# A change to a kernel

A Trainium2 kernel in raw Bass. Each change is traced through the code before it is run; then its result is given, and at the end why.

## The inputs

From the reference program:

~~~python
D_MODEL = 1024
BATCH = 1
SEQ = 512
DEPTH = 2
DEC_BATCH = 1
DEC_SEQ = 32
PAST_LEN = 256
CHUNK = 64
Q_BLOCK = 128
N_MEM = 256
MEM_HEADS = 4
MEM_HEAD = D_MODEL // MEM_HEADS
MEM_SCALE = MEM_HEAD ** -0.5
RG_WIDTH = D_MODEL // 4
RG_BLOCKS = 4
RG_BLOCK = RG_WIDTH // RG_BLOCKS
CONV_W = 4
LRU_C = 8.0
RW_HEADS = 4
RW_HEAD = 64
RW_WIDTH = RW_HEADS * RW_HEAD
RW_DECAY_LORA = 32
RW_A_LORA = 32
RW_G_LORA = 64
RW_IN = 3 * RW_WIDTH + RW_DECAY_LORA + RW_A_LORA + RW_G_LORA
RW_SPLITS = [RW_WIDTH, 2 * RW_WIDTH, 3 * RW_WIDTH, 3 * RW_WIDTH + RW_DECAY_LORA,
             3 * RW_WIDTH + RW_DECAY_LORA + RW_A_LORA]
GN_EPS = 64e-5
L2_EPS = 1e-12
MLA_HEADS = 8
QK_NOPE = 64
QK_ROPE = 32
V_HEAD = 64
Q_LORA = 256
KV_LORA = 128
MLA_IN = Q_LORA + KV_LORA + QK_ROPE
MLA_WIDTH = MLA_HEADS * V_HEAD
MLA_SCALE = (QK_NOPE + QK_ROPE) ** -0.5
ROPE_BASE = 10000.0
MIX_IN = 2 * RG_WIDTH + RW_IN + MLA_IN
MIX_SPLITS = [RG_WIDTH, 2 * RG_WIDTH, 2 * RG_WIDTH + RW_IN]
EPS = 1e-6
~~~

The reference program's inputs, by name, type and shape:

~~~text
x_prompt: float32 [1, 512, 1024]
x_sample: float32 [1, 32, 1024]
state_rg_conv: float32 [2, 1, 3, 256]
state_rg_h: float32 [2, 1, 256]
state_rw_shift: float32 [2, 1, 896]
state_rw_wkv: float32 [2, 1, 4, 64, 64]
cache_mla_ckv: float32 [2, 1, 256, 128]
cache_mla_krope: float32 [2, 1, 256, 32]
cache_mem_k: float32 [2, 1, 256, 4, 256]
cache_mem_v: float32 [2, 1, 256, 4, 256]
mem_prompt: float32 [1, 256, 1024]
norm_mix: float32 [2, 1024]
w_in: float32 [2, 1024, 1824]
rg_conv_w: float32 [2, 4, 256]
rg_conv_b: float32 [2, 256]
rg_wa: float32 [2, 4, 64, 64]
rg_ba: float32 [2, 256]
rg_wx: float32 [2, 4, 64, 64]
rg_bx: float32 [2, 256]
rg_lambda: float32 [2, 256]
rw_mu: float32 [2, 896]
rw_w0: float32 [2, 256]
rw_w2: float32 [2, 32, 256]
rw_a0: float32 [2, 256]
rw_a2: float32 [2, 32, 256]
rw_g2: float32 [2, 64, 256]
rw_k_k: float32 [2, 256]
rw_k_a: float32 [2, 256]
rw_r_k: float32 [2, 4, 64]
rw_gn_w: float32 [2, 256]
rw_gn_b: float32 [2, 256]
mla_q_norm: float32 [2, 256]
mla_kv_norm: float32 [2, 128]
mla_w_uq: float32 [2, 256, 8, 96]
mla_w_uk: float32 [2, 128, 8, 64]
mla_w_uv: float32 [2, 128, 8, 64]
w_out: float32 [2, 1024, 1024]
norm_mem: float32 [2, 1024]
norm_mem_kv: float32 [2, 1024]
mem_w_q: float32 [2, 1024, 4, 256]
mem_w_k: float32 [2, 1024, 4, 256]
mem_w_v: float32 [2, 1024, 4, 256]
mem_w_o: float32 [2, 4, 256, 1024]
norm_ffn: float32 [2, 1024]
ffn_w1: float32 [2, 1024, 4096]
ffn_w2: float32 [2, 4096, 1024]
norm_final: float32 [1024]
~~~

## The kernel

This version passes the check below. Parts that the changes do not touch are left out, as marked.

~~~python
import numpy as np
import concourse.bass as bass
from concourse import mybir
from contextlib import ExitStack
DEPTH, SEQ, DEC, PAST, D = 2, 512, 32, 256, 1024
T = SEQ + DEC
HALF = T // 2
KT = D // 128
MEM, MHEADS = 256, 4
RG_COLS, CONV = 2, 4
RGW = (CONV - 1) + SEQ + (CONV - 1) + DEC
XCW = RGW - (CONV - 1)
# ... lines 13 to 15 left out
CH = 64
# ... lines 17 to 20 left out
HEADS, NOPE, ROPE = 8, 64, 32
# ... lines 22 to 24 left out
KEYS = T + PAST
# ... lines 26 to 50 left out
for _name, _w in (("ident", 128), ("ones", 128), ("bones", 128), ("mask2", 256), ("lev", 7 * CH),
                  ("id64", CH), ("cos", T), ("sin", T), ("reset", FR), ("maskk", SEQ), ("g_final", 8)):
# ... lines 53 to 55 left out
IN = ["x6", "g0", "g1", "x2", "x3", "x0", "x1", "gate0", "gate1", "cq0", "cq1", "ckv", "x4", "x5", "kr"]
# ... lines 57 to 71 left out
def evac_value(layer, tile):
    eng = EVAC_ENGINE[STREAM[tile][0]]
    return eng, layer * EVAC_PER_LAYER[eng] + sum(
        EVAC_ENGINE[t[0]] == eng and t in EVACUATED for t in STREAM[:tile + 1])
OUTS = [("y_out", (128, 8, T)), ("last_out", (DEPTH, 128, 30)), ("wkv_out", (DEPTH, 128, 2, 2, 64)),
# ... lines 77 to 88 stand in the diff
    MEM_STEPS += [("score", _u), ("turn", _u - 1) if _u else ("", 0),
                  ("weigh", 4 * (_h - 1) + _b) if _h and _b < 4 else ("", 0)] + [("", 0)] * (_b == 4)
MEM_STEPS += [("turn", len(MUNITS) - 1)] + [("weigh", 4 * MHEADS - 4 + _i) for _i in range(4)]
DIVIDES = {_i + 2: _n for _i, (_kind, _n) in enumerate(MEM_STEPS) if _kind == "score"}
def chunks_of(g):
    return (0, 1) if g < NG - 1 else (0,)
LANES = [list(range(0, NG - 1, 2)), [NG - 1] + list(range(1, NG - 1, 2))]
def lane_of(g):
    return int(g in LANES[1])
def _rec_steps():
    lanes = []
    for groups in LANES:
        lane = []
        for g in groups:
            lane += [("tokens", g, 0), ("score_l", g, 0), ("score_m", g, 0), ("merge", g, 0)]
            for b in range(1, LEVELS):
                lane += [("cross", g, b), ("merge", g, b)]
            lane += [("solve", g, 0), ("blocks", g, 0)] + [("state", g, c) for c in chunks_of(g)]
        lanes.append(lane)
    alone = len(lanes[1]) - len(lanes[0]) - 3
    lanes[1], first = lanes[1][alone:], lanes[1][:alone]
    slots = [("factor", 0, i) for i in range(FACTOR_STEPS)] + first
    for pair in zip(*lanes):
        slots += pair
    return slots + lanes[1][-3:], FACTOR_STEPS + alone
# ... lines 114 to 120 stand in the diff
    for i in range(len(REC_STEPS)):
        order += "r"
        if i < FACTOR_STEPS:
            order += ("", "aaa", "aaa", "a", "a")[i]
# ... lines 125 to 130 left out
    return order + "a" * (ATT_STEPS - order.count("a"))
TURNS = _turns()
PER_LAYER = {
# ... lines 134 to 139 left out
    "decay_cum": 1, "decay_exp": 1, "factors": 1,
    "tok_T": NG, "tok_out": NG, "score_l": NG, "score_l_out": NG, "score_m": NG, "score_m_out": NG,
    "cross": (LEVELS - 1) * NG, "cross_out": (LEVELS - 1) * NG, "merge": LEVELS * NG, "merge_out": LEVELS * NG,
    "mv": NG, "mv_out": NG, "solve": NG, "solve_out": NG, "blocks": NG, "blocks_out": NG,
# ... lines 144 to 151 stand in the diff
}
def build(nc, wall, lw_d, vec_d, cst_d, x_d, mem_d, mks_d, mvs_d, outs):
    F32, F32R = mybir.dt.float32, mybir.dt.float32r
    ALU = mybir.AluOpType
# ... lines 156 to 158 left out
    with ctx:
# ... lines 160 to 166 left out
        def carve(at, limit, **shapes):
            got = []
            for name, shape in shapes.items():
                col[name] = at
                got.append(place(name, at, (128,) + shape, F32)[(slice(None),) * (len(shape) + 1)])
# ... lines 172 to 176 left out
        xT, hT, ring, lw, vec, derv, cst, rs, stat, last_rows, mrs = carve(
            0, ARENA, xT=(8, T), hT=(8, T), ring=(RING, 8, 128), lw=(NLW,), vec=(DEPTH, NV), derv=(DEPTH, 12),
# ... lines 179 to 185 left out
        xs, kk, cq, ckv, kr, rg, gate, raw, ell, bneg, aq, ak, aP, aPT = carve(
# ... lines 187 to 199 left out
        S, = carve(col["end"], MIX, S=(3, 2, CH))
# ... lines 201 to 204 left out
        LG, MG, XX, P, TK, BK = ([a, b] for a, b in zip(ctx0, ctx1))
# ... lines 206 to 216 left out
        PS = ctx.enter_context(nc.psum_tensor("PS", [128, 8 * 512], F32))
        def C(name, a, b, rows=slice(0, 128)):
            return cst[rows, CST[name] + a:CST[name] + b]
        def V(l, name, i=0):
            return vec[:, l, VEC[name] + i:VEC[name] + i + 1]
        def W(name, a, b, rows=slice(0, 128)):
            return lw[rows, LW[name] + a:LW[name] + b]
        def bc(ap, n):
            return ap.unsqueeze(1).to_broadcast([ap.shape[0], n, ap.shape[-1]])
        def plain(ap):
            return ap.bitcast(F32)
        def pair(ap, n=2):
            return ap.rearrange("p (a b) -> p a b", a=n)
        ident, ones, bones = (C(n, 0, 128) for n in ("ident", "ones", "bones"))
        rows_of = [slice(0, 64), slice(64, 128)]
# ... lines 232 to 237 left out
        def bank(i, a=0, b=512):
            return PS[:, i * 512 + a:i * 512 + b]
# ... lines 240 to 253 left out
        before = dict(sq_ready=8, sq_added=7, rms_sum=1, rms_rstd=1)
        def at(l, name, i=1):
            return before.get(name, 0) + l * PER_LAYER[name] + i
        def tile_no(l, st, i=0):
            return l * NT + TILE[(st, i)]
        def wait_tile(e, l, st, i):
            e.wait_ge(pe_done, tile_no(l, st, i) + 1)
        def wait_evac(e, l, st, i):
# ... lines 262 to 290 stand in the diff
            mine = [step for step in REC_STEPS if step[0] == kind]
# ... lines 292 to 297 stand in the diff
            left = list(programs)
            while left:
                left = [p for p in left if next(p, "end") != "end"]
        def values_bank(l, i):
# ... lines 302 to 306 left out
        def _(e):
# ... lines 308 to 320 left out
            for k in range(8):
                e.wait_ge(y_ready, k + 1)
                e.dma_start(outs["y_out"][:, k, :], hT[:, k, :]).then_inc(stored["y"], 16)
            e.wait_ge(stored["y"], 16 * 8)
        @block.gpsimd
        def _(e):
# ... lines 327 to 336 left out
            for l in range(DEPTH):
# ... lines 338 to 345 left out
                e.tensor_copy(pair(last_rows[:, 26:30]), rh[:, :, SEQ - 1:T:DEC]).then_inc(s["rows_kept"], 1)
                for c, a in ((0, SEQ), (3, RGW - 3)):
                    e.tensor_copy(pair(last_rows[:, 14:26])[:, :, c:c + 3], rg[:, :, a:a + 3])
                wait_evac(e, l, "in", IN.index("x5"))
# ... lines 350 to 359 left out
                e.wait_ge(s["state_out"], at(l, "state_out", nth("state", NG - 1)))
# ... lines 361 to 387 left out
        def _(e):
            def mm(out, a, b, start=True, stop=True):
                return e.matmul(out, lhsT=a, rhs=b, start=start, stop=stop)
# ... lines 391 to 401 left out
            def beside_in(l, i):
                if i == 0:
                    rms(3 * l)
                elif i in (2, 3):
# ... lines 406 to 412 left out
                    rows = slice(32 * m, 32 * m + 32)
# ... lines 414 to 444 left out
            def dense_steps(l, st, group=None, h_from=0):
                for i in range(*((0, {"in": N_IN}.get(st, 8)) if group is None else (8 * group, 8 * group + 8))):
# ... lines 447 to 482 left out
                    if (st, i) == ("out", 1) and l == 0:
                        e.wait_ge(msq_added, 7)
                        mm(bank(6, 0, MEM), ones, msq[:, 0, :]).then_inc(mem_sum, 1)
# ... lines 486 to 490 left out
            for l in range(DEPTH):
                dense(l, "in", h_from=0)
                def part(out, a, b, start=True):
                    return e.matmul(out, lhsT=a, rhs=b, start=start, stop=True, skip_group_check=True)
                def tokens(g):
                    x, n = lane_of(g), 64 * len(chunks_of(g))
                    cols = slice(GRP * g, GRP * g + n)
                    e.wait_ge(s["factors"], at(l, "factors"))
                    i = LANES[x].index(g)
                    if i:
                        p = LANES[x][i - 1]
                        e.wait_ge(s["y_out"], at(l, "y_out", nth("state", p, chunks_of(p)[-1])))
                    for t in range(2):
                        e.transpose(bank(2 * x, 128 * t, 128 * t + 128)[0:n, :], xs[:, 4 + t, cols], ident)
                        e.transpose(bank(2 * x, 256 + 128 * t, 384 + 128 * t)[0:n, :], afr[:, 0, t, cols], ident)
                        e.transpose(bank(2 * x + 1, 128 * t, 128 * t + 128)[0:n, :], be[:, t, cols], ident)
                        last = e.transpose(bank(2 * x + 1, 256 + 128 * t, 384 + 128 * t)[0:n, :], ke[:, t, cols],
                                           ident)
                    last.then_inc(s["tok_T"], 1)
                def quads(g):
                    return [(h, c) for h, c in ((0, 0), (1, 1), (0, 1), (1, 0)) if c in chunks_of(g)]
                def score_l(g):
                    x = lane_of(g)
                    e.wait_ge(s["tok_out"], at(l, "tok_out", nth("tokens", g)))
                    for t in range(2):
                        for h, c in quads(g):
                            f = frames(g, c)
                            part(bank(2 * x + h, 128 * t, 128 * t + 128)[rows_of[c], :], bf[rows_of[h], t, f],
                                 afr[rows_of[h], :, t, f])
# ... lines 520 to 526 stand in the diff
                    x = lane_of(g)
                    e.wait_ge(s["score_l_out"], at(l, "score_l_out", nth("score_l", g)))
                    for t in range(2):
                        for h, c in quads(g):
                            f = frames(g, c)
                            last = part(bank(2 * x + h, 128 * t, 128 * t + 128)[rows_of[c], :], kf[rows_of[h], t, f],
                                        afr[rows_of[h], :, t, f])
                    last.then_inc(s["score_m"], 1)
# ... lines 535 to 571 stand in the diff
                    x = lane_of(g)
                    e.wait_ge(s["merge_out"], at(l, "merge_out", nth("merge", g, LEVELS - 1)))
                    e.wait_ge(s["mv_out"], at(l, "mv_out", nth("solve", g)))
                    for t in range(2):
                        for h in range(2):
                            for c in chunks_of(g):
                                r, v = rows_of[c], 2 * t + h
                                last = part(bank(2 * x, 128 * v, 128 * v + 128)[r, :], XX[x][r, 1, 2 * h + t, :],
                                            TK[x][r, 1:3, 64 * v:64 * v + 64])
                    last.then_inc(s["solve"], 1)
                def blocks(g):
                    x = lane_of(g)
                    e.wait_ge(s["solve_out"], at(l, "solve_out", nth("solve", g)))
                    WY = TK[x][:, 1:3, :].rearrange("p a (b n) -> p (a b) n", b=2)
                    for t in range(2):
                        for i, (h, c) in enumerate(quads(g)):
                            r, v, w = rows_of[c], 2 * t + h, 2 * h + t
                            o = bank(2 * x + c)[rows_of[h], :]
                            tok = [m[r, 64 * v:64 * v + 64] for m in (TK[x][:, 0, :], BK[x][:, 0, :], BK[x][:, 1, :])]
                            V, B, Ke = tok
                            part(o[:, 128 + 64 * t:192 + 64 * t], Ke, V, t == 0)
                            part(o[:, 64 * t:64 * t + 64], WY[r, v, 0:64], B, False)
                            part(o[:, 256 + 64 * t:320 + 64 * t], WY[r, v, 0:64], LG[x][r, w, 64:128], False)
                            part(o[:, 384 + 64 * t:448 + 64 * t], V, MG[x][r, w, 64:128], False)
                        for h, c in quads(g):
                            r, v, w = rows_of[c], 2 * t + h, 2 * h + t
# ... lines 598 to 602 left out
                def state(g, c):
                    x, n = lane_of(g), 2 * g + c
                    e.wait_ge(s["blocks_out"], at(l, "blocks_out", nth("blocks", g)))
                    if 0 < n < NCH - 1:
                        e.wait_ge(s["state_out"], at(l, "state_out", nth("state", (n - 1) // 2, (n - 1) % 2)))
# ... lines 608 to 616 left out
                def recurrence():
                    for kind, g, b in REC_STEPS:
# ... lines 619 to 624 left out
                        elif kind == "cross":
                            cross(g, b)
# ... lines 627 to 634 left out
                        yield
                    yield from group_norm()
                def group_norm():
# ... lines 638 to 640 left out
                    yield
# ... lines 642 to 644 left out
                    yield
                    e.wait_ge(s["gn_rstd"], at(l, "gn_rstd"))
                    for t in range(2):
                        last = halves(Q(t), W("low", 128 * t, 128 * t + 128, rows_of[1]), xs[64:128, 6, 0:T])
                    last.then_inc(s["g_out"], 1)
                    yield
                def project(n):
# ... lines 652 to 675 stand in the diff
                        nk = 128 * b + 128
                        mm(o[:, 0:nk], aq[0:MKD, h % 2, 128 * b:128 * b + 128],
                           ak[0:MKD, h % 2, 0:nk]).then_inc(s["a_score"], 1)
                    else:
                        mm(o[0:DEC, 0:KEYS - SEQ], aq[0:QKD, h % 2, SEQ:T],
                           ak[0:QKD, h % 2, SEQ:KEYS]).then_inc(s["a_score"], 1)
                def turn(u):
                    h, b = UNITS[u]
                    e.wait_ge(s["a_norm"], at(l, "a_norm", u + 1))
                    if u:
                        e.wait_ge(s["a_T_out"], at(l, "a_T_out", u))
                    if b < 4:
                        for j in range(b + 1):
                            last = e.transpose(bank(6, 128 * j, 128 * j + 128),
                                               aP[:, u % 2, 128 * j:128 * j + 128], ident)
                    else:
                        e.transpose(bank(6, 0, DEC)[0:DEC, :], aP[0:DEC, u % 2, 0:DEC], ident[0:DEC, 0:DEC])
                        for j in range(2):
                            last = e.transpose(bank(6, 128 * j + 128, 128 * j + 128 + DEC),
                                               aP[0:DEC, u % 2, DEC + 128 * j:DEC + 128 * j + 128],
                                               ident[0:DEC, 0:DEC])
                    last.then_inc(s["a_T"], 1)
# ... lines 698 to 713 stand in the diff
                                      aPT[:, u % 2, 128 * j + 128:128 * j + 128 + DEC], False, j == 1)
# ... lines 715 to 732 stand in the diff
                    yield
# ... lines 734 to 740 stand in the diff
                    src = ckv[:, 128 * n:128 * n + (128 if n < 4 else DEC)] if n < 5 else \
                        W("ckv", 128 * (n - 5), 128 * (n - 4))
                    wait_bank(e, l, ("v", n))
                    mm(bank(bank_of(("v", n)))[0:src.shape[-1], :], src, W("uv", 0, 512)).then_inc(s["v_mm"], 1)
# ... lines 745 to 750 left out
                def attention_mem():
                    for kind, n in MEM_STEPS:
                        if kind == "score":
# ... lines 754 to 761 left out
                            m = 128 if b < 4 else DEC
                            keys = mkp if b < 4 else mks
                            for j in range(2):
                                last = mm(bank(4 + u % 2, 0, MEM)[0:m, :], mq[:, 2 * h + j, 128 * b:128 * b + m],
# ... lines 766 to 796 left out
        def _(e):
            steps = 0
            def act(out, in_, f, **kw):
                return e.activation(out, in_, f, **kw)
# ... lines 801 to 805 left out
            def split(n):
# ... lines 807 to 809 left out
                act(wH[:, n % SPLIT], ring[:, n % RING], ACT.Copy).then_inc(w_hi, 1)
# ... lines 811 to 824 left out
            def scaled_hi(l, gain, k):
                act(hH[:, k, :], xT[:, k, :], ACT.Copy, scale=V(l, gain, k)).then_inc(s["h_hi"], 1)
            def mixed_hi(src, k):
                act(hH[:, k, :], src[:, k, :], ACT.Copy).then_inc(s["h_hi"], 1)
# ... lines 829 to 837 left out
            for l in range(DEPTH):
                for i in range(N_IN):
# ... lines 840 to 888 left out
                    elif i == 12:
                        wait_evac(e, l, "in", IN.index("ckv"))
                        act(lat_sq[:, 0:2, :], cq, ACT.Square)
                        act(lat_sq[:, 2, :], ckv, ACT.Square).then_inc(s["lat_sq"], 1)
# ... lines 893 to 897 left out
                def decays():
                    e.wait_ge(s["decay_cum"], at(l, "decay_cum"))
                    act(decay.rearrange("p n t -> p t n"),
                        Lc.rearrange("p t (n i) -> p t n i", i=CH)[:, :, :, CH - 1], ACT.Exp, scale=-1.0)
# ... lines 902 to 905 left out
                def tokens_out(g):
                    x, r = lane_of(g), live(g)
                    e.wait_ge(s["tok_T"], at(l, "tok_T", nth("tokens", g)))
                    act(TK[x][r, 0:2, :], pair(bank(2 * x))[r], ACT.Copy)
                    act(BK[x][r], pair(bank(2 * x + 1))[r], ACT.Copy).then_inc(s["tok_out"], 1)
# ... lines 911 to 922 stand in the diff
                    act(TK[x][r, 1:3, :], pair(bank(2 * x))[r], ACT.Copy).then_inc(s["solve_out"], 1)
                def recurrence():
                    for kind, g, b in REC_STEPS:
                        if kind == "factor" and b == 2:
# ... lines 927 to 933 left out
                        yield
                    yield from group_norm()
                def group_norm():
                    e.wait_ge(s["gn_mean"], at(l, "gn_mean"))
                    act(ell[:, :, 0:T], yrw[:, :, 0:T], ACT.Square).then_inc(s["gn_sq"], 1)
                    yield
# ... lines 940 to 944 left out
                    yield
                    yield
                    e.wait_ge(stored["wkv"], 32 * (l + 1))
                    split(tile_no(l, "out", 0))
                    split(tile_no(l, "out", 1))
                    yield
                def nope_out(n):
# ... lines 952 to 958 stand in the diff
                def keys_out(n):
# ... lines 960 to 967 stand in the diff
                    h, b = UNITS[u]
                    e.wait_ge(s["a_T"], at(l, "a_T", u + 1))
                    if b < 4:
                        last = act(aPT[:, u % 2, 0:128 * b + 128], bank(6, 0, 128 * b + 128), ACT.Copy)
                    else:
                        act(aPT[0:DEC, u % 2, 0:DEC], bank(6, 0, DEC)[0:DEC, :], ACT.Copy)
                        last = act(pair(aPT[:, u % 2, 128:384])[:, :, 0:DEC],
                                   pair(bank(6, 128, 384))[:, :, 0:DEC], ACT.Copy)
                    last.then_inc(s["a_T_out"], 1)
                def head_out(u):
                    h, b = UNITS[u]
# ... lines 979 to 1010 stand in the diff
                    if j == 5:
                        e.wait_ge(s["rg_done"], at(l, "rg_done"))
                    n = DEC if j == 4 else 128
                    e.wait_ge(s["v_mm"], at(l, "v_mm", j + 1))
                    act(values(j)[0:n, :], bank(bank_of(("v", j)))[0:n, :], ACT.Copy).then_inc(s["v_out"], 1)
# ... lines 1016 to 1018 left out
                e.wait_ge(s["a_o"], at(l, "a_o", 40))
                for k in range(8):
                    mixed_hi(hT if k >= 2 else rgo, k)
                for i in range(8):
# ... lines 1023 to 1033 left out
                    if i == 5:
                        e.wait_ge(s["mem_scaled"], at(l, "mem_scaled"))
                        act(memH[:, :, :], mem32, ACT.Copy).then_inc(s["mem_hi"], 1)
                    wait_evac(e, l, "out", i)
                    square(3 * l + 1, i)
                for st in ("mk", "mv"):
                    for i in range(8):
# ... lines 1041 to 1050 left out
                        if st == "mk":
                            act(mkp[:, i, :], bank(2 * (tile_no(l, st, i) % 2), 0, 256),
                                ACT.Copy).then_inc(evac["act"], 1)
                        else:
                            o = values_bank(l, i) * 512
                            act(mvp[:, :, 128 * i - 128:128 * i + 128], pair(PS[:, o:o + 1024])[:, :, 0:256],
                                ACT.Copy).then_inc(evac["act"], 1)
# ... lines 1058 to 1063 left out
                def attention_mem():
                    for kind, n in MEM_STEPS:
# ... lines 1066 to 1071 left out
                        elif kind == "turn":
# ... lines 1073 to 1075 left out
                            act(mPT[:, h % 2, :, 128 * b:128 * b + m], pair(bank(6, 0, 256))[:, :, 0:m],
                                ACT.Copy).then_inc(s["m_T_out"], 1)
                        elif kind == "weigh":
                            a, b = ((0, SEQ), (SEQ, T))[n % 2]
                            e.wait_ge(s["m_pv"], at(l, "m_pv", n + 1))
                            act(oT[:, n // 2, a:b], bank(7, 0, b - a), ACT.Copy).then_inc(s["m_o"], 1)
# ... lines 1082 to 1115 left out
        def _(e):
# ... lines 1117 to 1171 left out
            for l in range(DEPTH):
# ... lines 1173 to 1178 left out
                for i, name in enumerate(IN):
# ... lines 1180 to 1184 left out
                    if name[0] == "x":
                        tt(raw[:, t, 1:1 + SEQ], ps[:, 0:SEQ], rs[:, 0:SEQ], ALU.mult)
                        tt(raw[:, t, 2 + SEQ:RWW], ps[:, SEQ:T], rs[:, SEQ:T], ALU.mult).then_inc(evac["dve"], 1)
# ... lines 1188 to 1203 left out
                    elif name == "ckv":
                        tt(ckv, ps, rs, ALU.mult).then_inc(evac["dve"], 1)
                    elif name == "kr":
                        tt(kr[rope, :], ps[rope, :], C("cos", 0, T, rope), ALU.mult)
                        tt(aq[rope, 0, :], ps[swap, :], C("sin", 0, T, swap), ALU.mult).then_inc(evac["dve"], 1)
# ... lines 1209 to 1213 left out
                    else:
                        tt(rg[:, t, 3:3 + SEQ], ps[:, 0:SEQ], rs[:, 0:SEQ], ALU.mult)
                        tt(rg[:, t, 6 + SEQ:RGW], ps[:, SEQ:T], rs[:, SEQ:T], ALU.mult).then_inc(evac["dve"], 1)
# ... lines 1217 to 1265 left out
                    elif i == 12:
# ... lines 1267 to 1271 left out
                        stt(ckv, ckv, V(l, "kv_norm"), lat_r[:, 1, :], ALU.mult, ALU.mult).then_inc(s["ckv_n"], 1)
# ... lines 1273 to 1281 left out
                def decay_sums(i):
                    if i == 0:
                        for t in range(2):
                            ins = e.tensor_tensor_scan(Lc[:, t, :], C("reset", 0, FR), ell[:, t, :], 0.0, ALU.mult,
# ... lines 1286 to 1289 left out
                    by_chunk = lambda m: m.rearrange("p t (n i) -> p (t n) i", i=CH)
                    end = by_chunk(Lc)[:, :, CH - 1:CH].to_broadcast([128, 2 * NCH, CH])
# ... lines 1292 to 1300 left out
                    tt(bf, bneg, bf, ALU.mult)
                    tt(afr[:, 1, :, :], xs[:, 0:2, :], afr[:, 1, :, :], ALU.mult).then_inc(s["factors"], 1)
                def score_l_out(g):
                    x, r = lane_of(g), live(g)
# ... lines 1305 to 1321 stand in the diff
                    e.wait_ge(s["solve"], at(l, "solve", nth("solve", g)))
                    n = len(chunks_of(g))
                    d = decay[:, 2 * g:2 * g + n, :].rearrange("p c t -> p (c t)")
                    link(tt(P[x][:, 0:2 * n, :], bc(C("id64", 0, CH), 2 * n),
                            d.unsqueeze(2).to_broadcast([128, 2 * n, CH]), ALU.mult))
                def blocks_out(g):
                    x, n = lane_of(g), len(chunks_of(g))
                    e.wait_ge(s["blocks"], at(l, "blocks", nth("blocks", g)))
                    AD, rp = halves_of(XX[x])
                    tt(XX[x][:, 0, 0:2 * n, :].rearrange("p (c t) n -> p c (t n)", t=2), two_banks(x, 0, 128)[:, 0:n, :],
                       P[x][:, 0:2 * n, :].rearrange("p (c t) n -> p c (t n)", t=2), ALU.add)
                    for c in chunks_of(g):
                        ins = tt(rp[:, c, :, :], pair(bank(2 * x + c, 256, 384)), afr[:, 1, :, frames(g, c)], ALU.add)
                    ins.then_inc(s["blocks_out"], 1)
                def states_out(g, c):
                    x, n = lane_of(g), 2 * g + c
                    e.wait_ge(s["state_mm"], at(l, "state_mm", nth("state", g, c)))
                    m = min(CH, T - CH * n)
                    e.tensor_copy(S[:, 2 if n == NCH - 1 else (n + 1) % 2, :, :], pair(bank(2 * x + c, 128, 256))).then_inc(s["state_out"], 1)
                    e.tensor_copy(yrw[:, :, CH * n:CH * n + m], pair(bank(2 * x + c, 384, 512))[:, :, 0:m])\
                        .then_inc(s["y_out"], 1)
                def recurrence():
                    for kind, g, b in REC_STEPS:
# ... lines 1345 to 1359 left out
                        yield
                    yield from group_norm()
                def group_norm():
# ... lines 1363 to 1366 left out
                    yield
                    yield
# ... lines 1369 to 1375 left out
                    for t in range(2):
                        ins = tt(hT[:, 2 + t, :], Q(t), yrw[:, t, 0:T], ALU.mult)
                    ins.then_inc(s["rw_y"], 1)
                    yield
                    split(tile_no(l, "out", 0))
                    split(tile_no(l, "out", 1))
                    yield
                def queries_out(n):
# ... lines 1384 to 1390 stand in the diff
                    tt(q[rope, :], ps[rope, :], C("cos", a, b, rope), ALU.mult)
                    tt(rs[rope, a:b], ps[swap, :], C("sin", a, b, swap), ALU.mult).then_inc(s["q_read"], 1)
                    e.wait_ge(s["q_read"], at(l, "q_read", i))
                    tt(q[rope, :], q[rope, :], rs[rope, a:b], ALU.add).then_inc(s["q_out"], 1)
# ... lines 1395 to 1405 left out
                def size(b):
                    return (128, 128 * b + 128) if b < 4 else (DEC, KEYS - SEQ)
                def attention():
                    for j in range(2):
                        e.tensor_copy(ak[rope, j, 0:T], kr[rope, :])
# ... lines 1411 to 1423 stand in the diff
                    yield
                weave(recurrence(), attention())
                for k in range(8):
                    mixed_lo(l, 8, hT if k >= 2 else rgo, k)
# ... lines 1428 to 1501 left out
            for k in range(8):
                stt(hT[:, k, :], xT[:, k, :], C("g_final", k, k + 1), rs, ALU.mult, ALU.mult).then_inc(y_ready, 1)
# ... lines 1504 to 1508 left out
def _constants(norm_final):
    f = np.float32
    c = np.zeros((128, NCST), f)
    def put(name, a, rows=slice(0, 128)):
# ... lines 1513 to 1515 left out
    same = row // CH == col // CH
# ... lines 1517 to 1540 left out
def kernel(**inputs):
# ... lines 1542 to 1546 left out
    def rows(m):
# ... lines 1548 to 1555 left out
    def put(name, at, m, r=slice(0, 128)):
# ... lines 1557 to 1615 left out
    last = o["last_out"]
# ... lines 1617 to 1623 left out
    ckv = o["ckv_out"].transpose(0, 2, 1)[:, None]
# ... lines 1625 to 1630 left out
~~~

## The check

Each version is built for the chip and then run in the instruction-level simulator with its race detector on. The run must end, and the outputs must be finite and agree with the reference within bounds. A version can fail by a data race, a semaphore race, a deadlock, NaN or inf, wrong values, a read of memory that it has not written, or a refusal by the build. The simulator fills memory that was never written with NaN and refuses most reads of bytes that still belong to an earlier tile.

## Change 1, to the kernel above

~~~diff
--- before.py
+++ after.py
@@ -77,12 +77,14 @@
         ("ckv_out", (DEPTH, 128, T)), ("kr_out", (DEPTH, ROPE, T)),
         ("memk_out", (DEPTH, 128, 8, MEM)), ("memv_out", (DEPTH, 128, 2, D))]
 UNITS = [(h, b) for h in range(HEADS) for b in range(5)]
-PIECES = [(0, 256), (256, 512), (512, T)]
-USES = [("v", j) for j in range(5)] + [("p", 3), ("p", 4), ("v", 5), ("v", 6), ("p", 0), ("p", 1), ("p", 2)]
+PIECES = [(0, T // 2), (T // 2, T), (0, T // 2), (T // 2, T), (T, KEYS)]
+USES = [("v", j) for j in range(5)] + [("p", p) for p in (2, 3, 4)] + [("v", 5), ("v", 6), ("p", 0), ("p", 1)]
+FIRST = len(USES)
 for _u, (_h, _b) in enumerate(UNITS):
-    USES.append(("s", _u))
+    USES += [("s", _u)] + [("w", _u - 2)] * (_u > 1)
     if _h + 1 < HEADS:
         USES.append(("p", 5 * (_h + 1) + _b))
+USES += [("w", len(UNITS) - 2), ("w", len(UNITS) - 1)]
 MUNITS = [(h, b) for h in range(MHEADS) for b in range(5)]
 MEM_STEPS = [("", 0)] * 18
 for _u, (_h, _b) in enumerate(MUNITS):
@@ -114,7 +116,7 @@
 LEVELS = 6
 FACTOR_STEPS = 5
 REC_STEPS, ALONE = _rec_steps()
-ATT_STEPS = 3 + 2 * len(UNITS) + 1
+ATT_STEPS = 2 + 2 * len(UNITS) + 1
 NORM_STEPS = 4
 def _turns():
     order = ""
@@ -144,8 +146,8 @@
     "state_mm": NCH, "state_out": NCH, "y_out": NCH,
     "gn_sum": 4, "gn_mean": 1, "gn_sq": 1, "gn_rstd": 1, "g_out": 1, "rw_y": 1,
     "lat_sq": 1, "lat_sum": 1, "lat_rstd": 1, "cq_n": 1, "ckv_n": 1, "kr_ready": 1,
-    "v_mm": 7, "v_out": 7, "q_mm": 3 * HEADS, "q_read": 3 * HEADS, "nope_out": 3 * HEADS, "q_out": 3 * HEADS, "k_mm": 2 * HEADS,
-    "k_out": 2 * HEADS,
+    "v_mm": 7, "v_out": 7, "q_mm": 2 * HEADS, "q_read": 2 * HEADS, "nope_out": 2 * HEADS, "q_out": 2 * HEADS, "k_mm": 3 * HEADS,
+    "k_out": 3 * HEADS,
     "a_score": 40, "a_max": 40, "a_exp": 40, "a_norm": 40, "a_T": 40, "a_T_out": 40, "a_pv": 40, "a_o": 40,
     "m_score": 20, "m_max": 20, "m_exp": 20, "m_norm": 20, "m_T": 20, "m_T_out": 20, "m_pv": 16, "m_o": 16,
     "mem_scaled": 1, "mem_hi": 1, "memn": 1, "hid_sq": 32, "hid_hi": 32, "hid_lo": 32,
@@ -262,29 +264,36 @@
             eng, v = evac_value(l, TILE[(st, i)])
             e.wait_ge(evac[eng], v)
         def bank_of(use):
-            return 4 + USES.index(use) % 2
+            i = USES.index(use)
+            return 4 + (i % 2 if i < FIRST else use[0] != "s")
         def values(j):
             return av[:, (j + 2) % 7, :]
         def wait_bank(e, l, use):
-            i = USES.index(use)
-            if i < 2:
+            same = [u for u in USES[:USES.index(use)] if bank_of(u) == bank_of(use)]
+            if not same:
                 return
-            kind, n = USES[i - 2]
+            kind, n = same[-1]
             if kind == "v":
                 e.wait_ge(s["v_out"], at(l, "v_out", n + 1))
             elif kind == "s":
                 e.wait_ge(s["a_exp"], at(l, "a_exp", n + 1))
-            elif n % 5 < 3:
-                e.wait_ge(s["q_read"], at(l, "q_read", 3 * (n // 5) + n % 5 + 1))
-                e.wait_ge(s["nope_out"], at(l, "nope_out", 3 * (n // 5) + n % 5 + 1))
+            elif kind == "w":
+                e.wait_ge(s["a_o"], at(l, "a_o", n + 1))
+            elif n % 5 < 2:
+                e.wait_ge(s["q_read"], at(l, "q_read", 2 * (n // 5) + n % 5 + 1))
+                e.wait_ge(s["nope_out"], at(l, "nope_out", 2 * (n // 5) + n % 5 + 1))
             else:
-                e.wait_ge(s["k_out"], at(l, "k_out", 2 * (n // 5) + n % 5 - 2))
+                e.wait_ge(s["k_out"], at(l, "k_out", 3 * (n // 5) + n % 5 - 1))
         def weave(recurrence, attention):
             for turn in TURNS:
                 next(recurrence if turn == "r" else attention, None)
             for program in (recurrence, attention):
                 for _ in program:
                     pass
+        def weighed(n):
+            return bank(5, 0, n)
+        def crossed(x, a=0, b=256):
+            return bank(7, 256 * x + a, 256 * x + b)
         def two_banks(x, a, b, rows=slice(0, 128)):
             return PS[rows, 1024 * x:1024 * x + 1024].rearrange("p (h n) -> p h n", h=2)[:, :, a:b]
         def nth(kind, g, b=0):
@@ -292,6 +301,8 @@
             return mine.index((kind, g, b)) + 1
         def live(g):
             return slice(0, 64 * len(chunks_of(g)))
+        def far(g):
+            return slice(0, 128) if len(chunks_of(g)) == 2 else rows_of[1]
         def frames(g, c):
             return slice(GRP * g + CH * c, GRP * g + CH * c + CH)
         def in_turn(*programs):
@@ -520,7 +531,7 @@
                     for t in range(2):
                         for h, c in quads(g):
                             f = frames(g, c)
-                            last = part(bank(2 * x + h, 256 + 64 * t, 320 + 64 * t)[rows_of[c], :],
+                            last = part(bank(2 * x + h, 256 + 64 * t, 320 + 64 * t)[rows_of[1 - c], :],
                                         afr[rows_of[h], 0, t, f], bf[rows_of[h], t, f])
                     last.then_inc(s["score_l"], 1)
                 def score_m(g):
@@ -535,37 +546,43 @@
                 def cross(g, b):
                     x = lane_of(g)
                     e.wait_ge(s["merge_out"], at(l, "merge_out", nth("merge", g, b - 1)))
+                    if nth("cross", g, b) > 1:
+                        e.wait_ge(s["cross_out"], at(l, "cross_out", nth("cross", g, b) - 1))
                     for w in range(4):
                         for c in chunks_of(g):
                             r = rows_of[c]
-                            last = part(bank(2 * x + 1, 64 * w, 64 * w + 64)[r, :], LG[x][r, w, 0:64],
+                            last = part(crossed(x, 64 * w, 64 * w + 64)[rows_of[1 - c], :], LG[x][r, w, 0:64],
                                         XX[x][r, 0, w, :])
                     last.then_inc(s["cross"], 1)
                 def merge(g, b):
                     x = lane_of(g)
                     if b == 0:
                         e.wait_ge(s["score_m_out"], at(l, "score_m_out", nth("score_m", g)))
+                        for c in range(2):
+                            q = rows_of[1 - c]
+                            unit = ident[q, CH * (1 - c):CH * (1 - c) + CH], bc(C("id64", 0, CH, q), 4)
+                            part(pair(bank(2 * x, 0, 256), 4)[rows_of[c]], *unit)
+                            part(pair(bank(2 * x + 1, 0, 256), 4)[q], *unit)
                         for c in chunks_of(g):
-                            r = rows_of[c]
-                            unit = ident[r, CH * c:CH * c + CH]
-                            part(pair(bank(2 * x), 8)[r], unit, bc(C("id64", 0, CH, r), 8))
-                            part(bank(2 * x, 0, 256)[r, :], unit, P[x][r].rearrange("p a b -> p (a b)"), False)
+                            q = rows_of[1 - c]
+                            part(bank(2 * x, 0, 256)[rows_of[c], :], ident[q, CH * (1 - c):CH * (1 - c) + CH],
+                                 P[x][q].rearrange("p a b -> p (a b)"), False)
                     else:
                         e.wait_ge(s["cross_out"], at(l, "cross_out", nth("cross", g, b)))
                     for w in range(4):
                         for c in chunks_of(g):
-                            r = rows_of[c]
+                            r, q = rows_of[c], rows_of[1 - c]
                             if 0 < b < LEVELS - 1:
-                                part(bank(2 * x, 64 * w, 64 * w + 64)[r, :], XX[x][r, 1, w, :], P[x][r, w, :], False)
-                            last = part(bank(2 * x, 256 + 64 * w, 320 + 64 * w)[r, :], P[x][r, w, :],
-                                        XX[x][r, 1, w, :] if b else C("id64", 0, CH, r), False)
+                                part(bank(2 * x, 64 * w, 64 * w + 64)[r, :], XX[x][q, 1, w, :], P[x][q, w, :], False)
+                            last = part(bank(2 * x + 1, 64 * w, 64 * w + 64)[q, :], P[x][q, w, :],
+                                        XX[x][q, 1, w, :] if b else C("id64", 0, CH, q), False)
                     last.then_inc(s["merge"], 1)
                     if b == LEVELS - 1:
                         for t in range(2):
                             for h in range(2):
                                 for c in chunks_of(g):
                                     r, v = rows_of[c], 2 * t + h
-                                    last = part(bank(2 * x + 1, 256 + 64 * v, 320 + 64 * v)[r, :],
+                                    last = part(bank(2 * x, 256 + 64 * v, 320 + 64 * v)[r, :],
                                                 MG[x][r, 2 * h + t, 0:64], TK[x][r, 0, 64 * v:64 * v + 64])
                         last.then_inc(s["mv"], 1)
                 def solve(g):
@@ -652,24 +669,21 @@
                     h, p = n // 5, n % 5
                     wait_bank(e, l, ("p", n))
                     o = bank(bank_of(("p", n)))
-                    if p < 3:
-                        a, b = PIECES[p]
+                    a, b = PIECES[p]
+                    if p < 2:
                         for k in range(2):
                             last = mm(o[:, 0:b - a], W("uq", (k * HEADS + h) * 128, (k * HEADS + h + 1) * 128),
                                       cq[:, k, a:b], k == 0, k == 1)
                         last.then_inc(s["q_mm"], 1)
-                    elif p == 3:
-                        mm(o[0:64, :], W("uk", 64 * h, 64 * h + 64), ckv[:, 0:SEQ]).then_inc(s["k_mm"], 1)
                     else:
-                        mm(o[0:64, 0:DEC], W("uk", 64 * h, 64 * h + 64), ckv[:, SEQ:T])
-                        mm(o[0:64, DEC:DEC + PAST], W("uk", 64 * h, 64 * h + 64),
-                           W("ckv", 0, PAST)).then_inc(s["k_mm"], 1)
+                        mm(o[0:64, 0:b - a], W("uk", 64 * h, 64 * h + 64),
+                           ckv[:, a:b] if p < 4 else W("ckv", 0, PAST)).then_inc(s["k_mm"], 1)
                 def score(u):
                     h, b = UNITS[u]
                     if b == 0:
-                        e.wait_ge(s["q_out"], at(l, "q_out", 3 * h + 3))
-                        e.wait_ge(s["nope_out"], at(l, "nope_out", 3 * h + 3))
-                        e.wait_ge(s["k_out"], at(l, "k_out", 2 * h + 2))
+                        e.wait_ge(s["q_out"], at(l, "q_out", 2 * h + 2))
+                        e.wait_ge(s["nope_out"], at(l, "nope_out", 2 * h + 2))
+                        e.wait_ge(s["k_out"], at(l, "k_out", 3 * h + 3))
                     wait_bank(e, l, ("s", u))
                     o = bank(bank_of(("s", u)))
                     if b < 4:
@@ -698,16 +712,15 @@
                 def weigh(u):
                     h, b = UNITS[u]
                     e.wait_ge(s["a_T_out"], at(l, "a_T_out", u + 1))
-                    if u >= 1:
-                        e.wait_ge(s["a_o"], at(l, "a_o", u))
+                    wait_bank(e, l, ("w", u))
                     rows = rows_of[h % 2]
                     if b < 4:
-                        o = bank(7, 0, 128)[rows, :]
+                        o = weighed(128)[rows, :]
                         for j in range(b + 1):
                             last = mm(o, values(j)[:, 64 * h:64 * h + 64], aPT[:, u % 2, 128 * j:128 * j + 128],
                                       j == 0, j == b)
                     else:
-                        o = bank(7, 0, DEC)[rows, :]
+                        o = weighed(DEC)[rows, :]
                         mm(o, values(4)[0:DEC, 64 * h:64 * h + 64], aPT[0:DEC, u % 2, 0:DEC], True, False)
                         for j in range(2):
                             last = mm(o, values(5 + j)[:, 64 * h:64 * h + 64],
@@ -715,18 +728,18 @@
                     last.then_inc(s["a_pv"], 1)
                 def attention():
                     e.wait_ge(s["cq_n"], at(l, "cq_n"))
-                    for p in range(3):
+                    for p in range(2):
                         project(p)
                         yield
                     for u, (h, b) in enumerate(UNITS):
                         score(u)
-                        if u:
-                            turn(u - 1)
+                        if u >= 2:
+                            weigh(u - 2)
                         yield
                         if h + 1 < HEADS:
                             project(5 * (h + 1) + b)
-                        if u >= 2:
-                            weigh(u - 2)
+                        if u:
+                            turn(u - 1)
                         yield
                     turn(len(UNITS) - 1)
                     weigh(len(UNITS) - 2)
@@ -734,7 +747,7 @@
                     weigh(len(UNITS) - 1)
                 e.wait_ge(s["ckv_n"], at(l, "ckv_n"))
                 e.wait_ge(s["bonus"], at(l, "bonus", 2))
-                for kind, n in USES[:9]:
+                for kind, n in USES[:FIRST - 2]:
                     if kind == "p":
                         project(n)
                         continue
@@ -911,12 +924,16 @@
                 def merged_out(g, b):
                     x, r = lane_of(g), live(g)
                     e.wait_ge(s["merge"], at(l, "merge", nth("merge", g, b)))
-                    i = b == LEVELS - 1
-                    act(XX[x][r, i:2, :, :].rearrange("p a b n -> p (a b) n"),
-                        pair(bank(2 * x, 256 * i, 512), 8 - 4 * i)[r], ACT.Copy).then_inc(s["merge_out"], 1)
-                    if i:
+                    if b < LEVELS - 1:
+                        act(XX[x].rearrange("p a b n -> p a (b n)"), two_banks(x, 0, 256), ACT.Copy)\
+                            .then_inc(s["merge_out"], 1)
+                    else:
+                        for c in chunks_of(g):
+                            last = act(XX[x][rows_of[c], 1, :, :], pair(bank(2 * x + 1, 0, 256), 4)[rows_of[1 - c]],
+                                       ACT.Copy)
+                        last.then_inc(s["merge_out"], 1)
                         e.wait_ge(s["mv"], at(l, "mv", nth("solve", g)))
-                        act(TK[x][r, 2, :], bank(2 * x + 1, 256, 512)[r, :], ACT.Copy).then_inc(s["mv_out"], 1)
+                        act(TK[x][r, 2, :], bank(2 * x, 256, 512)[r, :], ACT.Copy).then_inc(s["mv_out"], 1)
                 def solved_out(g):
                     x, r = lane_of(g), live(g)
                     e.wait_ge(s["solve"], at(l, "solve", nth("solve", g)))
@@ -952,7 +969,7 @@
                     h, p = n // 5, n % 5
                     if h >= 2:
                         e.wait_ge(s["a_score"], at(l, "a_score", 5 * (h - 1)))
-                    e.wait_ge(s["q_mm"], at(l, "q_mm", 3 * h + p + 1))
+                    e.wait_ge(s["q_mm"], at(l, "q_mm", 2 * h + p + 1))
                     a, b = PIECES[p]
                     act(aq[0:64, h % 2, a:b], bank(bank_of(("p", n)), 0, b - a)[0:64, :],
                         ACT.Copy).then_inc(s["nope_out"], 1)
@@ -960,8 +977,8 @@
                     h = n // 5
                     if h >= 2:
                         e.wait_ge(s["a_score"], at(l, "a_score", 5 * (h - 1)))
-                    e.wait_ge(s["k_mm"], at(l, "k_mm", 2 * h + n % 5 - 2))
-                    a, b = (0, SEQ) if n % 5 == 3 else (SEQ, KEYS)
+                    e.wait_ge(s["k_mm"], at(l, "k_mm", 3 * h + n % 5 - 1))
+                    a, b = PIECES[n % 5]
                     act(ak[0:64, h % 2, a:b], bank(bank_of(("p", n)), 0, b - a)[0:64, :],
                         ACT.Copy).then_inc(s["k_out"], 1)
                 def turned_out(u):
@@ -979,32 +996,32 @@
                     n = 128 if b < 4 else DEC
                     e.wait_ge(s["a_pv"], at(l, "a_pv", u + 1))
                     rows = rows_of[h % 2]
-                    act(hT[rows, 4 + h // 2, 128 * b:128 * b + n], bank(7, 0, n)[rows, :],
+                    act(hT[rows, 4 + h // 2, 128 * b:128 * b + n], weighed(n)[rows, :],
                         ACT.Copy).then_inc(s["a_o"], 1)
                 def attention():
-                    for p in range(3):
+                    for p in range(2):
                         nope_out(p)
                         yield
                     for u, (h, b) in enumerate(UNITS):
                         n, nk = (128, 128 * b + 128) if b < 4 else (DEC, KEYS - SEQ)
+                        if u >= 2:
+                            head_out(u - 2)
                         e.wait_ge(s["a_max"], at(l, "a_max", u + 1))
                         act(aP[0:n, u % 2, 0:nk], bank(bank_of(("s", u)), 0, nk)[0:n, :], ACT.Exp, scale=MLA_SCALE,
                             bias=stat[0:n, 18 + u % 2:19 + u % 2],
                             accum_out=stat[0:n, 20 + u % 2:21 + u % 2]).then_inc(s["a_exp"], 1)
+                        yield
+                        if h + 1 < HEADS:
+                            (nope_out if b < 2 else keys_out)(5 * (h + 1) + b)
                         if u:
                             turned_out(u - 1)
-                        yield
-                        if h + 1 < HEADS:
-                            (nope_out if b < 3 else keys_out)(5 * (h + 1) + b)
-                        if u >= 2:
-                            head_out(u - 2)
                         yield
                     turned_out(len(UNITS) - 1)
                     head_out(len(UNITS) - 2)
                     yield
                     head_out(len(UNITS) - 1)
                 e.wait_ge(s["rows_kept"], at(l, "rows_kept", 2))
-                for kind, j in USES[:9]:
+                for kind, j in USES[:FIRST - 2]:
                     if kind == "p":
                         keys_out(j)
                         continue
@@ -1305,17 +1322,18 @@
                     e.wait_ge(s["score_l"], at(l, "score_l", nth("score_l", g)))
                     tt(pair(LG[x].rearrange("p a n -> p (a n)"))[r], two_banks(x, 0, 256, r),
                        bc(C("mask2", 0, 256, r), 2)[:, :, :], ALU.mult)
-                    tt(pair(P[x].rearrange("p a n -> p (a n)"))[r], two_banks(x, 256, 384, r),
-                       bc(C("lev", 0, 128, r), 2), ALU.mult).then_inc(s["score_l_out"], 1)
+                    q = far(g)
+                    tt(pair(P[x].rearrange("p a n -> p (a n)"))[q], two_banks(x, 256, 384, q),
+                       bc(C("lev", 0, 128, q), 2), ALU.mult).then_inc(s["score_l_out"], 1)
                 def score_m_out(g):
                     x, r = lane_of(g), live(g)
                     e.wait_ge(s["score_m"], at(l, "score_m", nth("score_m", g)))
                     tt(pair(MG[x].rearrange("p a n -> p (a n)"))[r], two_banks(x, 0, 256, r),
                        bc(C("mask2", 0, 256, r), 2), ALU.mult).then_inc(s["score_m_out"], 1)
                 def cross_out(g, b):
-                    x, r = lane_of(g), live(g)
+                    x, r = lane_of(g), far(g)
                     e.wait_ge(s["cross"], at(l, "cross", nth("cross", g, b)))
-                    tt(P[x][r], pair(bank(2 * x + 1, 0, 256), 4)[r], bc(C("lev", CH * b + CH, CH * b + 2 * CH, r), 4),
+                    tt(P[x][r], pair(crossed(x), 4)[r], bc(C("lev", CH * b + CH, CH * b + 2 * CH, r), 4),
                        ALU.mult).then_inc(s["cross_out"], 1)
                 def diagonals(g):
                     x = lane_of(g)
@@ -1384,7 +1402,7 @@
                     h, p = n // 5, n % 5
                     if h >= 2:
                         e.wait_ge(s["a_score"], at(l, "a_score", 5 * (h - 1)))
-                    i = 3 * h + p + 1
+                    i = 2 * h + p + 1
                     e.wait_ge(s["q_mm"], at(l, "q_mm", i))
                     a, b = PIECES[p]
                     q, ps = aq[:, h % 2, a:b], bank(bank_of(("p", n)), 0, b - a)
@@ -1411,13 +1429,13 @@
                         e.tensor_copy(ak[rope, j, T:KEYS], W("kr", 0, PAST, rope))
                         e.tensor_copy(aq[chunk_rows, j, :], C("cos", 0, T, chunk_rows))
                         e.tensor_copy(ak[chunk_rows, j, 0:SEQ], C("maskk", 0, SEQ, chunk_rows))
-                    for p in range(3):
+                    for p in range(2):
                         queries_out(p)
                         yield
                     for u, (h, b) in enumerate(UNITS):
                         maximum(u, "a", *size(b), MLA_SCALE, bank_of(("s", u)))
                         yield
-                        if h + 1 < HEADS and b < 3:
+                        if h + 1 < HEADS and b < 2:
                             queries_out(5 * (h + 1) + b)
                         normalise(u, "a", aP, *size(b))
                         yield
~~~

### Trace

1. Hunks in diff order.
   - `PIECES` becomes five column ranges. `USES` gains `w` entries and `FIRST` is added.
   - `ATT_STEPS` drops by one.
   - `q_*`/`nope_out` become 2 per head, `k_*` 3 per head.
   - `bank_of`, `wait_bank`: banks 4 and 5. New `weighed` (bank 5), `crossed` (bank 7), `far`.
   - `score_l`, `cross`, `merge`, mv: output row halves and banks 2x, 2x+1 and 7.
   - `project`, `score`, `weigh`, attention order on the tensor queue.
   - `merged_out`, `nope_out`, `keys_out`, `head_out`, attention order on the scalar queue.
   - `score_l_out`, `cross_out`, `queries_out` and its loop on the vector queue.

2. Shapes of `PIECES`. T = 544 and KEYS = 800, giving (0,272), (272,544), (0,272), (272,544), (544,800). Widths are 272, 272, 272, 272, 256, each within one 512-column bank. Queries cover 0..544. Keys cover 0..800, with `W("ckv", 0, PAST)` 256 wide for p = 4. No column of `aq` or `ak` is left unwritten.

3. The opening bank sequence. `USES` starts v0..v4, p2, p3, p4, v5, v6, p0, p1, so `FIRST` = 12 and the bank is 4 + i%2. The prephase `USES[:FIRST - 2]` takes ten entries, ending at v6, and p0, p1 follow in `attention()`. p4 (bank 5) waits on p2: `k_out` 3*0+2-1 = 1. v5 (bank 4) waits on p3: 2. v6 waits on p4: 3. Both queues run the list in one order, so the counts name the right increments.

4. The steady sequence. Entries are s_u, w_(u-2), p, matching `score(u)`, `weigh(u - 2)`, then `project`. Scores sit in bank 4, the rest in bank 5.
   - s0 waits on p0 (`q_read` 1, `nope_out` 1), s1 on `a_exp` 1, and `a_exp` follows `a_max`, so the maximum's read is covered.
   - p5 waits on p1 (2), p6 on p5 (3), w0 on p6 (4), p7 on `a_o` 1, w1 on p7 (`k_out` 3+2-1 = 4).
   - Head 7 has no p, so w waits on the preceding w.
   - Last: w38 on `a_o` 38, w39 on `a_o` 39.
   Every reuse of bank 5 waits for its readers on both engines.

5. Can the moved `turn`, `weigh` and `head_out` lock up? At slot A(u) the tensor queue does score(u), weigh(u-2); the scalar queue does head_out(u-2), exp(u). score(u) needs exp(u-1), from A(u-1). weigh(u-2) needs turned_out(u-2) and the projection's evacuation, both at B(u-1). At B(u), project needs head_out(u-2), from A(u), and turn(u-1) needs normalise(u-1), from B(u-1). All needs point to earlier slots or acyclically within one. For the tail, turn(39), weigh(38), weigh(39) meet turned_out(39), head_out(38), head_out(39) in the same order. No cycle.

6. Buffers under the new order. exp(u) writes `aP[u%2]`, read by turn(u-2); the scalar queue already waited for `a_T` of u-2 at B(u-1). turned_out(u-1) writes `aPT`, read by weigh(u-3), whose `a_pv` head_out(u-3) awaited at A(u-1). Bank 6 keeps `e.wait_ge(s["a_T_out"], at(l, "a_T_out", u))`. `aq`/`ak` reuse keeps the `a_score` wait 5*(h-1).

7. Step counts. Each program yields 2 + 80 + 1 = 83 = `ATT_STEPS`, and `weave` drains remnants anyway. Score 0 now comes one attention slot earlier, but all engines share `TURNS`, so the slot order stays consistent.

8. Bank 7 is now shared by both lanes' `cross`. Could lane 1's matmuls write while the vector engine reads lane 0's columns? The Trainium skill's PSUM page states that different columns of one bank and quadrant still collide. The new line `e.wait_ge(s["cross_out"], at(l, "cross_out", nth("cross", g, b) - 1))` holds each cross until the preceding one in `REC_STEPS` was read, across lanes. With nth = 2 the wait is for 1; at the last, nth = 25 with five groups, it is for 24. The first cross of a layer has no such wait, but the previous layer's final cross_out fed a merge long finished. The old bank 7 user, weigh, is now in bank 5. Memory attention's use comes after the layer's `a_o` and recurrence. Earlier users in the omitted input lines cannot be inspected; the verdict does not rest on them.

9. `score_l` now writes rows 1-c in bank 2x+h, contracting over rows h. `score_l_out` reads `far(g)`: all rows, or 64:128 for the single-chunk group, which is where c = 0 landed. So P holds chunk c in rows 1-c. The masks `lev` and `id64` were used on both halves before.

10. `merge` at b = 0. For both c, identity goes with start into bank 2x rows c and bank 2x+1 rows q = 1-c, so all 128 rows of both banks' columns 0:256 are written even for the single chunk. P[q] then adds into bank 2x rows c, and P[q] transposed into bank 2x+1 rows q. `merged_out` copies `two_banks(x, 0, 256)` into XX: slot 0 holds chunk c in rows c, slot 1 in rows q. `cross` reads LG[r] and XX[r, 0] and writes rows 1-c; `merge` b > 0 reads XX[q, 1] with P[q]. Halves match in each operand.

11. Does any start clear a running sum? The skill's PSUM page says a first matmul clears bits over the whole bank in its quadrants. Cross has moved to bank 7, and its other-lane columns are not accumulating. Bank 2x+1 sees no start between b = 0 and 5. Bank 2x sees one from mv at b = 5, after its last addition at b = 4 and that level's copy (`merge(5)` follows cross_out, cross, merge_out(4)). The sums survive.

12. Row-tile hazard. In merge, bank 2x rows c come only from row tile 1-c, and bank 2x+1 rows q only from row tile q. mv puts row tile c on bank 2x rows c, but after the earlier writes were evacuated. No quadrant is met by two row tiles at once.

13. The last level. The scalar engine reads bank 2x+1 while mv writes bank 2x, different banks. It moves rows 1-c to rows c in XX slot 1, [64,4,64] each side, after `merge` completed its reads of XX. A start-partition shift of 64 is quadrant aligned. `solve` then reads XX[r, 1] and waits for `mv_out` before overwriting bank 2x. `blocks` waits for `solve_out`, later on the scalar queue than both reads.

14. Weighing. No fault emerged in the printed lines. The riskiest new access is the shared bank 7, closed by the `cross_out` wait on the previous cross; next is the row swap, closed by the shifted copy at the last level. The forecast is that the version passes, with some residue for omitted users of bank 7.

Verdict before the run: it passes the check (chance of passing: 85 in 100).

### Result

The version passed the check.

## Why change 1 passed

A near version failed with a data race:

~~~text
PsumBankConflict: PSUM bank conflict (core 0): Activation READ(PS) and the earlier PE WRITE(PS) both use PSUM bank 5, partitions 0-31, and nothing orders them: the earlier instruction is PE instruction #778 and engine Activation is only synchronized with PE instructions through #777.
Prior Instruction I-1720 :  PE Matmult wait:S[a_T_out]>=1 out=[dt.float32@PS_set+2944:[[4096, 64], [1, 128]]] in=[dt.float32@aPT_77_set:[[1024, 128], [1, 128]], dt.float32@av_78_set+1024:[[3584, 128], [1, 64]]] start_tensor_calc=True stop_tensor_calc=True tile_size=(128, 64) tile_position=(0, 0)  update:S[a_pv]++1
[cut]
~~~

From that version to this one (the hunks that bear on the fault; 3 others are left out):

~~~diff
--- before.py
+++ after.py
@@ -82,7 +82,8 @@
 FIRST = len(USES)
 for _u, (_h, _b) in enumerate(UNITS):
-    USES.append(("s", _u))
+    USES += [("s", _u)] + [("w", _u - 2)] * (_u > 1)
     if _h + 1 < HEADS:
         USES.append(("p", 5 * (_h + 1) + _b))
+USES += [("w", len(UNITS) - 2), ("w", len(UNITS) - 1)]
 MUNITS = [(h, b) for h in range(MHEADS) for b in range(5)]
 MEM_STEPS = [("", 0)] * 18
@@ -265,5 +266,5 @@
         def bank_of(use):
             i = USES.index(use)
-            return 4 + (i % 2 if i < FIRST else use[0] == "p")
+            return 4 + (i % 2 if i < FIRST else use[0] != "s")
         def values(j):
             return av[:, (j + 2) % 7, :]
@@ -277,4 +278,6 @@
             elif kind == "s":
                 e.wait_ge(s["a_exp"], at(l, "a_exp", n + 1))
+            elif kind == "w":
+                e.wait_ge(s["a_o"], at(l, "a_o", n + 1))
             elif n % 5 < 2:
                 e.wait_ge(s["q_read"], at(l, "q_read", 2 * (n // 5) + n % 5 + 1))
@@ -289,5 +292,5 @@
                     pass
         def weighed(n):
-            return bank(5, 384, 384 + n)
+            return bank(5, 0, n)
         def crossed(x, a=0, b=256):
             return bank(7, 256 * x + a, 256 * x + b)
@@ -708,6 +713,5 @@
                     h, b = UNITS[u]
                     e.wait_ge(s["a_T_out"], at(l, "a_T_out", u + 1))
-                    if u >= 1:
-                        e.wait_ge(s["a_o"], at(l, "a_o", u))
+                    wait_bank(e, l, ("w", u))
                     rows = rows_of[h % 2]
                     if b < 4:
@@ -730,11 +734,11 @@
                     for u, (h, b) in enumerate(UNITS):
                         score(u)
-                        if u:
-                            turn(u - 1)
+                        if u >= 2:
+                            weigh(u - 2)
                         yield
                         if h + 1 < HEADS:
                             project(5 * (h + 1) + b)
-                        if u >= 2:
-                            weigh(u - 2)
+                        if u:
+                            turn(u - 1)
                         yield
                     turn(len(UNITS) - 1)
@@ -1001,15 +1005,15 @@
                     for u, (h, b) in enumerate(UNITS):
                         n, nk = (128, 128 * b + 128) if b < 4 else (DEC, KEYS - SEQ)
+                        if u >= 2:
+                            head_out(u - 2)
                         e.wait_ge(s["a_max"], at(l, "a_max", u + 1))
                         act(aP[0:n, u % 2, 0:nk], bank(bank_of(("s", u)), 0, nk)[0:n, :], ACT.Exp, scale=MLA_SCALE,
                             bias=stat[0:n, 18 + u % 2:19 + u % 2],
                             accum_out=stat[0:n, 20 + u % 2:21 + u % 2]).then_inc(s["a_exp"], 1)
-                        if u:
-                            turned_out(u - 1)
                         yield
                         if h + 1 < HEADS:
                             (nope_out if b < 2 else keys_out)(5 * (h + 1) + b)
-                        if u >= 2:
-                            head_out(u - 2)
+                        if u:
+                            turned_out(u - 1)
                         yield
                     turned_out(len(UNITS) - 1)
~~~

The likeliest break was bank 5, shared by projections and `weigh`. The message's write lands at 2944 = 5*512 + 384, 128 columns, updates `a_pv` and waits for `a_T_out` 1: it is `weigh(0)` under the old `bank(5, 384, 384 + n)`. There `project(7)` was issued just before it, and `weigh` waited only for `a_T_out` and earlier `a_o`. The reader is not named; likely it is `keys_out(7)`, whose `k_mm` wait orders it after the projection but not after the next matmul. Disjoint columns do not help: the Trainium skill's PSUM page has two engines collide by bank and quadrant.

This version puts `("w", _u - 2)` into `USES` and calls `wait_bank(e, l, ("w", u))`. So w0 waits on p6 (`q_read` and `nope_out` 4) and p7 waits for `a_o` 1. `weigh(u - 2)` now precedes `project`, and `head_out(u - 2)` precedes the exponential and with it the evacuation of the projection, so the two uses of bank 5 come in the same order on both queues. Hence bank 5 has one tenant at a time, and neither queue waits for something issued later on the other.

On a chip. No chip run of this version is shown, and a pass in the simulator leaves that open.

The trace in hindsight. The forecast was right. Step 4 decided it by walking bank 5 as one chain; step 5 showed that the new queue orders do not lock. Step 4 has one false clause: "Head 7 has no p, so w waits on the preceding w". The first, w33, follows p39, issued at u = 34, and waits for `k_out` 3*7 + 4 - 1 = 24; only w34 to w39 wait on a preceding w. The conclusion stands. Step 8's "nth = 25 with five groups" rests on the left-out value of `NG`, and its doubt about earlier users of bank 7 rested on left-out lines; the pass settles that doubt for the simulator. Step 14 called bank 7 riskiest, while the near version was caught at bank 5.

To carry over. When a matmul output moves into a PSUM bank that other outputs use, check that it joins the bank's wait chain in issue order on both queues; separate columns do not keep two engines apart in one bank and quadrant.
